# A change to a kernel

A Trainium2 kernel in raw Bass. Each change is traced through the code before it is run; then its result is given, and at the end why.

## The inputs

From the reference program:

~~~python
D_MODEL = 1024
BATCH = 1
SEQ = 256
DEPTH = 2
DEC_BATCH = 8
DEC_SEQ = 8
PAST_LEN = 256
PAGE_SIZE = 128
N_EVEN = (DEPTH + 1) // 2
N_ODD = DEPTH // 2
MOBA_HEADS = 8
MOBA_HEAD_DIM = 64
MOBA_BLOCK = 256
MOBA_TOPK = 3
QUERY_BLOCK = 128
ROPE_THETA = 10000.0
HG_HEADS = 4
HG_DK = 128
HG_DV = 128
HG_CHUNK = 64
LRU_WIDTH = D_MODEL
LRU_HEADS = 4
LRU_BLOCK = LRU_WIDTH // LRU_HEADS
CONV_WIDTH = 4
LRU_C = 8.0
N_GROUPS = 4
EXPERTS_PER_GROUP = 4
N_EXPERTS = N_GROUPS * EXPERTS_PER_GROUP
EXPERT_TOPK = 2
EXPERT_FF = D_MODEL // 2
NORM_EPS = 1e-6
MOBA_WIDTH = MOBA_HEADS * MOBA_HEAD_DIM
HG_KEY_WIDTH = HG_HEADS * HG_DK
HG_VAL_WIDTH = HG_HEADS * HG_DV
EVEN_SPLITS = (MOBA_WIDTH, 2 * MOBA_WIDTH, 3 * MOBA_WIDTH,
               3 * MOBA_WIDTH + HG_KEY_WIDTH,
               3 * MOBA_WIDTH + 2 * HG_KEY_WIDTH,
               3 * MOBA_WIDTH + 2 * HG_KEY_WIDTH + HG_VAL_WIDTH)
EVEN_IN_WIDTH = 3 * MOBA_WIDTH + 2 * HG_KEY_WIDTH + 2 * HG_VAL_WIDTH
~~~

The reference program's inputs, by name, type and shape:

~~~text
x_prompt: float32 [1, 256, 1024]
x_sample: float32 [8, 8, 1024]
c_prompt: float32 [1, 1024]
c_sample: float32 [8, 1024]
cache_k: float32 [1, 20, 128, 8, 64]
cache_v: float32 [1, 20, 128, 8, 64]
state_hgrn: float32 [1, 8, 4, 128, 128]
state_conv: float32 [1, 8, 3, 1024]
state_lru: float32 [1, 8, 1024]
page_table: int32 [8, 2]
ada_w: float32 [2, 1024, 6144]
ada_b: float32 [2, 6144]
norm_mix: float32 [2, 1024]
norm_ffn: float32 [2, 1024]
norm_final: float32 [1024]
w_in_even: float32 [1, 1024, 3584]
w_out_even: float32 [1, 1024, 1024]
hg_lower_bounds: float32 [2, 512]
hg_norm_w: float32 [1, 128]
w_in_odd: float32 [1, 1024, 2048]
conv_w: float32 [1, 4, 1024]
conv_b: float32 [1, 1024]
lru_wa: float32 [1, 4, 256, 256]
lru_ba: float32 [1, 1024]
lru_wx: float32 [1, 4, 256, 256]
lru_bx: float32 [1, 1024]
lru_lambda: float32 [1, 1024]
w_out_odd: float32 [1, 1024, 1024]
router_group_w: float32 [2, 1024, 4]
router_group_b: float32 [2, 4]
router_expert_w: float32 [2, 1024, 16]
router_expert_b: float32 [2, 16]
moe_w1: float32 [2, 16, 1024, 512]
moe_w3: float32 [2, 16, 1024, 512]
moe_w2: float32 [2, 16, 512, 1024]
~~~

## The kernel

This version passes the check below. Parts that the changes do not touch are left out, as marked.

~~~python
from contextlib import ExitStack
import numpy as np
import concourse.bass as bass
from concourse import mybir
P = 128
D = 1024
DT = D // P
NP_TOK, NS_SEQ, S_LEN = 256, 8, 8
NS_TOK = NS_SEQ * S_LEN
T = NP_TOK + NS_TOK
NSEQ = 1 + NS_SEQ
TT = 3
TROWS = (128, 128, 64)
HEADS, DH = 8, 64
PAIRS = HEADS // 2
HG = 4
CH = 8
NCHUNK = T // CH
PAGE = 128
PAST_PAGES = 2
GROUPS, EPG = 4, 4
NE = GROUPS * EPG
FF = 512
FT = FF // P
CONV = 4
N_PHYS = 20
EPS = 1e-6
SCALE = DH ** -0.5
FAR = -1e30
WIN = 72
SLOTS = 128
NOWHERE = 1000.0
PIECE = 4096
RING = 4
ADA_PIECES = 12
ADA_LAGS = 2
ADA_BESIDE = (1, 1, 1, 1, 1, 1, 1, 1, 0, 0)
ADA_HEADS = ADA_PIECES - ADA_LAGS - sum(ADA_BESIDE)
AT_ADA = 0
AT_EVEN = ADA_PIECES
AT_ADA1 = AT_EVEN + 4
AT_QKV = AT_ADA1 + ADA_PIECES - ADA_HEADS
AT_ADA_LATE = AT_QKV + 3
AT_EVEN_OUT = AT_ADA_LATE + ADA_HEADS
AT_MOE = (AT_EVEN_OUT + 2, AT_EVEN_OUT + 2 + 3 * NE + 7)
AT_ODD = AT_MOE[0] + 3 * NE
AT_LRU = AT_ODD + 4
AT_ODD_OUT = AT_LRU + 1
N_PIECES = AT_MOE[1] + 3 * NE
W1, W3, W2 = (0, 2, 5, 8), (1, 4, 7, 10), (3, 6, 9, 11)
assert AT_ODD_OUT + 2 == AT_MOE[1] and N_PIECES % RING == 0 and ADA_PIECES % RING == 0
C_ADAB = 0
C_NMIX = C_ADAB + 96
C_NFFN = C_NMIX + 16
C_NFIN = C_NFFN + 16
C_LB = C_NFIN + 8
C_HGW = C_LB + 8
C_CONVW = C_HGW + 1
C_CONVB = C_CONVW + 32
C_BA = C_CONVB + 8
C_BX = C_BA + 8
C_LAM = C_BX + 8
N_COLS = C_LAM + 8
K_ID = 0
K_COS = K_ID + P
K_SIN = K_COS + TT * DH
K_MP = K_SIN + TT * DH
K_MS = K_MP + 384
K_CM = K_MS + 256
K_RANK = K_CM + 4
K_EPS = K_RANK + 4
K_TRI = K_EPS + 1
K_IOTA = K_TRI + P
K_SGN = K_IOTA + P
K_OFF = K_SGN + NE
N_CONST = K_OFF + NE
ALU = mybir.AluOpType
ACT = mybir.ActivationFunctionType
F32 = mybir.dt.float32
BF16 = mybir.dt.bfloat16
AX = mybir.AxisListType.X
class Chain:
    def __init__(self, eng, sem):
        self.eng, self.sem, self.n, self.it, self.per = eng, sem, 0, None, 0
    def enter(self, it, per):
        self.it, self.per, self.start = it, per, self.n
    def leave(self, trips):
        assert self.n - self.start == self.per, (self.n - self.start, self.per)
        self.n, self.it = self.start + self.per * trips, None
    def __call__(self, ins):
        ins.then_inc(self.sem, 1)
        self.n += 1
        self.eng.wait_ge(self.sem, self.n if self.it is None else self.it * self.per + self.n)
def build(nc, I, O):
    ctx = ExitStack()
    with ctx:
        sems = {}
        def sem(name):
            if name not in sems:
                sems[name] = ctx.enter_context(nc.semaphore(name))
            return sems[name]
        def sb(name, *shape, dt=F32):
            return ctx.enter_context(nc.sbuf_tensor(name, list(shape), dt))
# ... lines 104 to 121 left out
        SCR = 24064
        scr = sb("scr", P, SCR)
        banks = ctx.enter_context(nc.psum_tensor("banks", [P, 8, 512], F32))
        ps = [banks[:, b, :] for b in range(8)]
        sadd = sb("sadd", P, 2, NS_TOK)
        def carve(at, *shape):
            n = int(np.prod(shape))
            assert at + n <= SCR, (at, n)
            v = scr[:, at:at + n]
            if len(shape) == 1:
                return v
            names = "abcd"[:len(shape)]
            return v.rearrange(f"p ({' '.join(names)}) -> p {' '.join(names)}",
                               **{c: s for c, s in zip(names, shape)})
        ident = const[:, K_ID:K_ID + P]
        B = HG * T
# ... lines 138 to 147 left out
        S_END = carve(12 * B, NSEQ, HG, P)
        S_ST = carve(12 * B + NSEQ * 512, 8, HG, P)
# ... lines 150 to 156 left out
        QX = carve(7168, PAIRS, NS_SEQ, 64)
        KV = [carve(at, 2, 2, 512) for at in (9216, 11264, 12 * B, 12 * B + 2048)]
# ... lines 159 to 168 left out
        def mrow(j):
            return (mrow0 if j < ADA_PIECES else mrow1 if j < 2 * ADA_PIECES - ADA_HEADS else mrow2)[:, j % 2, :]
        def ada_bank(j):
            return (j % 2, 2) if j < ADA_PIECES else (4, 5) if j < 2 * ADA_PIECES - ADA_HEADS else (6, 7)
# ... lines 173 to 190 left out
        sel = carve(472, TT, NE)
        fits = carve(520, 16)
        yacc = carve(4840, DT, T)
        cdiag = carve(600, TT, P)
        cb = carve(1000, 2, T)
        sig = carve(1640, 2, T)
        act = carve(2280, 2, FT, T)
        pick0 = carve(600, TT, 4, WIN)
        pick = carve(22400, TT * 4 * WIN // 2).bitcast(BF16)\
            .rearrange("p (t e n) -> p t e n", t=TT, e=4)
        rest = carve(21312, D)
        spread = carve(1464, 2, TT, SLOTS)
        now = carve(2232, 2, TT, 4)
        back = carve(2256, T)
        sg = carve(2576, 2, FT, WIN)
        utok = carve(7400, TT, D)
        uparts = carve(15848, 3 * TT * D // 2).bitcast(BF16).rearrange("p (i t n) -> p i t n", i=3, t=TT)
        acts = carve(10472, 4, FT, SLOTS)
        xe = carve(12520, DT, 4, WIN)
        ye = carve(14824, 2, 512)
        def shift(s):
            l, w = s // 2, s % 2
            return mods[:, l, 24 * w:24 * w + 8, :]
        def gate(s):
            l, w = s // 2, s % 2
            return mods[:, l, 24 * w + 16:24 * w + 24, :]
        block = ctx.enter_context(nc.Block())
        @block.sync
        def _(sp):
            for s in range(RING):
                sp.dma_start(ring[s][:, :], I["w"][s, :, :]).then_inc(sem(f"piece_in{s}"), 16)
            with sp.Fori(1, N_PIECES // RING) as r:
                for s in range(RING):
                    sp.wait_ge(sem(f"piece_used{s}"), r)
                    sp.dma_start(ring[s][:, :], I["w"][r * RING + s, :, :]).then_inc(sem(f"piece_in{s}"), 16)
        @block.gpsimd
        def _(pool):
# ... lines 228 to 248 left out
            def zero(l):
                pool.wait_ge(sem("u_ready"), 2 * l + 2)
                pool.memset(yacc, 0.0).then_inc(sem("zeroed"), 1)
                pool.memset(acts, 0.0).then_inc(sem("zeroed"), 1)
            psteps = Chain(pool, sem("pool_step"))
            def split(l):
                for t, r in enumerate(TROWS):
                    u = rest[0:r, :]
                    if TT * l + t:
                        pool.wait_ge(sem("utok_split"), TT * l + t)
                    pool.wait_ge(sem("utok_ev"), 6 * l + 2 * t + 2)
                    psteps(pool.tensor_tensor(u, utok[0:r, t, :], uparts[0:r, 0, t, :], ALU.subtract))
                    psteps(pool.tensor_copy(uparts[0:r, 1, t, :], u))
                    psteps(pool.tensor_tensor(u, u, uparts[0:r, 1, t, :], ALU.subtract))
                    pool.tensor_copy(uparts[0:r, 2, t, :], u).then_inc(sem("utok_split"), 1)
            pool.wait_ge(sem("kv_stored"), 64)
            zero(0)
# ... lines 266 to 277 left out
        def _(e):
            def loads(*which):
                for name, dst in which:
                    e.dma_start(dst, I[name]).then_inc(sem(f"{name}_in"), 16)
# ... lines 282 to 296 left out
            def router(l):
                for n, (dst, src) in enumerate(((rt[:, :, 4:8], rt[:, :, 0:4]), (rt[:, :, 41:42], rt[:, :, 40:41]))):
                    e.wait_ge(sem("rexp_in"), 2 * l + n + 1)
                    e.activation(dst, src, ACT.Exp).then_inc(sem("rexp_out"), 1)
            def dense(l):
                def expert(n, it=None):
                    for f in range(FT):
                        k = n * FT + f
                        base = 0 if it is None else it * (4 * FT)
                        e.wait_ge(sem(f"h1_ps{l}"), base + k + 1)
                        if it is not None or k >= 2:
                            e.wait_ge(sem(f"h13_used{l}"), base + k - 1)
                        e.activation(sig[:, f % 2, :], ps[2 * (f % 2)][:, 0:T], ACT.Sigmoid)\
                            .then_inc(sem(f"sg_ready{l}"), 1)
                for n in range(4):
                    expert(n)
                with e.Fori(1, 4) as it:
                    for n in range(4):
                        expert(n, it)
            def routed(l):
                def four(it=None):
                    def k(x, per):
                        return x if it is None else it * per + x
                    for d in range(DT):
                        e.wait_ge(sem(f"xe_ps{l}"), k(d + 1, DT))
                        e.copy(xe[:, d, :, :], ps[5 + d % 2][:, 0:4 * WIN].rearrange("p (e n) -> p e n", e=4))\
                            .then_inc(sem(f"xe_ev{l}"), 1)
                    for n in range(4):
                        e.wait_ge(sem(f"h1_ps{l}"), k(n + 1, 4))
                        if it is not None or n >= 2:
                            e.wait_ge(sem(f"act_in{l}"), k(n - 1, 4))
                        e.activation(sg[:, n % 2, :, :], ps[2 + n % 2][:, 0:FT * WIN].rearrange("p (f n) -> p f n", f=FT),
                                     ACT.Sigmoid).then_inc(sem(f"sg_ready{l}"), 1)
                        if n >= 2:
# ... lines 331 to 348 left out
            def ada_row(j, trips=None):
                k = 0 if trips is None else trips * RING
                e.wait_ge(sem("ada_ps"), k + j + 1)
                if trips is not None or j >= 2:
                    e.wait_ge(sem("ada_turned"), k + j - 1)
                e.copy(mrow(j), ps[ada_bank(j)[0]][0:NSEQ, :]).then_inc(sem("ada_row"), 1)
# ... lines 355 to 401 left out
            e.activation(aT, rT, ACT.Exp).then_inc(sem("a_ready"), 1)
            e.activation(t1, rT, ACT.Tanh, scale=-1.0).then_inc(sem("a_ready"), 1)
# ... lines 404 to 412 left out
        def _(pe):
            mm = pe.matmul
            def piece(n, rounds=None):
                v = 16 * (n // RING + 1)
                pe.wait_ge(sem(f"piece_in{n % RING}"), v if rounds is None else rounds * 16 + v)
            gone = []
            def used(n):
                gone.append(n % RING)
            def group(out, pairs, first=True, final=True):
                for i, (a, b) in enumerate(pairs):
                    last = mm(out, a, b, start=(first and i == 0), stop=(final and i == len(pairs) - 1))
                    if gone and i < len(pairs) - 1:
                        last.then_inc(sem(f"piece_used{gone.pop(0)}"), 1)
                return last
            def norm(n):
                for c in range(2):
                    pe.wait_ge(sem("sq_ready"), 2 * n + c + 1)
                for t, rows in enumerate(TROWS):
                    last = group(ps[7][0:rows, t:t + 1],
                                 [(tmp[:, k, P * t:P * t + rows], ones[:, 0:1]) for k in range(DT)])
                last.then_inc(sem("sumsq_ready"), 1)
                pe.wait_ge(sem("rdiag_ready"), n + 1)
                for t, rows in enumerate(TROWS):
                    last = mm(ps[6][:, P * t:P * t + rows], ones[0:rows, :], diag[0:rows, t, 0:rows],
                              start=True, stop=True)
                last.then_inc(sem("rstd_ready"), 1)
            def project(at, src, name, n0=0, src_tiles=DT):
                piece(at)
                for m in range(4):
                    n = n0 + m
                    if n >= 4:
                        pe.wait_ge(sem(f"{name}_ev"), n - 3)
                    last = group(ps[n % 4][:, 0:T],
                                 [(w8[at % RING][:, k, P * m:P * m + P], src[:, k, :]) for k in range(DT)])
                    last.then_inc(sem(f"{name}_ps"), 1)
                used(at)
            pe.wait_ge(sem("cT_in"), 16)
            def ada_product(j, at, trips=None):
                k = 0 if trips is None else trips * RING
                bank = ps[ada_bank(j)[0]]
                piece(at, trips)
                if j >= ADA_PIECES:
                    pe.wait_ge(sem("ada_row"), j)
                elif trips is not None or j >= 2:
                    pe.wait_ge(sem("ada_row"), k + j - 1)
                group(bank[0:NSEQ, :], [(cT[:, kk, :], w8[at % RING][:, kk, :]) for kk in range(DT)])\
                    .then_inc(sem("ada_ps"), 1)
                used(at)
            def ada_turn(j, trips=None):
                k = 0 if trips is None else trips * RING
                pe.wait_ge(sem("ada_row"), k + j + 1)
                if trips is not None or j >= 1:
                    pe.wait_ge(sem("ada_ev"), k + j)
                bank = ps[ada_bank(j)[1]]
                for m in range(4):
                    last = mm(bank[:, NSEQ * m:NSEQ * m + NSEQ], mrow(j)[:, P * m:P * m + P],
                              ident[0:NSEQ, 0:NSEQ], start=True, stop=True)
                last.then_inc(sem("ada_turned"), 1)
# ... lines 471 to 488 left out
            for d in range(CH):
                if d == 1:
                    pe.wait_ge(sem("ada_row"), ADA_PIECES + 1)
                X = (xlag, xlag2)[d % 2]
# ... lines 493 to 500 left out
            def turn(t, which=(0, 1)):
                rows = TROWS[t]
                if t == 0:
                    pe.wait_ge(sem("ktil_ready"), 1)
                for n in which:
                    src = (suf, prj[:, 8:12, :])[n]
                    if 2 * t + n >= 1:
                        pe.wait_ge(sem("turn_ev"), 2 * t + n)
                    for h in range(HG):
                        last = pe.transpose(ps[7][0:rows, P * h:P * h + P], src[:, h, P * t:P * t + rows], ident)
                    last.then_inc(sem("turn_ps"), 1)
# ... lines 512 to 526 left out
            def outputs(G):
                if G < 8:
                    pe.wait_ge(sem("chain"), 2 * G + 2)
                if G >= 1:
                    pe.wait_ge(sem("inter_ev"), G)
                for c in range(4):
                    j = 4 * G + c
                    for h in range(HG):
                        S = S_ST[:, j % 8, h, :] if G < 8 else S_END[:, j - 31, h, :]
                        last = mm(ps[6][:, 32 * h + 8 * c:32 * h + 8 * c + 8], S, prj[:, h, 8 * j:8 * j + 8],
                                  start=True, stop=True)
                last.then_inc(sem("inter_ps"), 1)
# ... lines 539 to 597 left out
            def prompt_scores(h):
                p, e = h // 2, 64 * (h % 2)
                if h >= 2:
                    pe.wait_ge(sem("pmask_done"), h - 1)
                o = ps[h % 2]
                mm(o[:, 0:128], qT[e:e + 64, p, 0:128], kTn[e:e + 64, p, 0:128], start=True, stop=True)
                mm(o[:, 128:384], qT[e:e + 64, p, 128:256], kTn[e:e + 64, p, 0:256], start=True, stop=True)\
                    .then_inc(sem("pscore_ps"), 1)
# ... lines 606 to 670 left out
            def project_out(at, src, name):
                for i in range(2):
                    project(at + i, src, name, 4 * i)
            pe.wait_ge(sem("spv_ev"), 4)
            project_out(AT_EVEN_OUT, mixT, "res0")
            def router(l):
                pe.wait_ge(sem("u_ready"), 2 * l + 2)
                if l == 0:
                    pe.wait_ge(sem("rw_in"), 16)
                    pe.wait_ge(sem("rb_in"), 16)
                for t, rows in enumerate(TROWS):
                    last = group(ps[5][0:rows, 20 * t:20 * t + 20],
                                 [(uT[:, k, P * t:P * t + rows], rw[:, l, k, :]) for k in range(DT)]
                                 + [(ones[0:1, 0:rows], rb[0:1, l, :])])
                last.then_inc(sem("logits_ps"), 1)
            def dense(l):
                def expert(n, it=None):
                    at1, at3, at2 = (AT_MOE[l] + w[n] for w in (W1, W3, W2))
                    r3 = None if it is None else it * 3
                    def k(v, per):
                        return v if it is None else it * (4 * per) + v
                    pe.wait_ge(sem(f"cdiag_ready{l}"), k(n + 1, 1))
                    for t, rows in enumerate(TROWS):
                        last = mm(ps[7][:, P * t:P * t + rows], ones[0:rows, :], cdiag[0:rows, t, 0:rows],
                                  start=True, stop=True)
                    last.then_inc(sem(f"cb_ps{l}"), 1)
                    piece(at1, r3)
                    piece(at3, r3)
                    for f in range(FT):
                        g = FT * n + f
                        if it is not None or g >= 2:
                            pe.wait_ge(sem(f"h13_used{l}"), k(g - 1, FT))
                        for i, at in enumerate((at1, at3)):
                            w = w8[at % RING]
                            last = group(ps[2 * (f % 2) + i][:, 0:T],
                                         [(w[:, kk, P * f:P * f + P], uT[:, kk, :]) for kk in range(DT)])
                            if f == FT - 1:
                                used(at)
                        last.then_inc(sem(f"h1_ps{l}"), 1)
                    piece(at2, r3)
                    pe.wait_ge(sem(f"act_ready{l}"), k(FT * (n + 1), FT))
                    for m in range(DT):
                        g = DT * n + m
                        if it is not None or g >= 3:
                            pe.wait_ge(sem(f"out_ev{l}"), k(g - 2, DT))
                        last = group(ps[4 + m % 3][:, 0:T],
                                     [(w4[at2 % RING][:, f, P * m:P * m + P], act[:, n % 2, f, :]) for f in range(FT)])
                        last.then_inc(sem(f"out_ps{l}"), 1)
                    used(at2)
                for n in range(4):
                    expert(n)
                with pe.Fori(1, 4) as it:
                    for n in range(4):
                        expert(n, it)
                group(ps[7][:, 0:1], [(ones[:, :], ones[:, 0:1])] * 2)
# ... lines 726 to 741 left out
            def routed(l):
                def four(it=None):
                    def k(x, per):
                        return x if it is None else it * per + x
# ... lines 746 to 749 left out
                    if later:
                        pe.wait_ge(sem("utok_split"), TT * (l + 1))
                    else:
                        pe.wait_ge(sem("utok_ev"), 6 * l + 6)
                    for d in range(DT):
                        if later or d >= 2:
                            pe.wait_ge(sem(f"xe_ev{l}"), k(d - 1, DT))
                        last = group(ps[5 + d % 2][:, 0:4 * WIN].rearrange("p (e n) -> p e n", e=4),
                                     [(uparts[0:r, i, t, P * d:P * d + P], pick[0:r, t, :, :])
                                      for t, r in enumerate(TROWS) for i in range(3)] if later else
                                     [(utok[0:r, t, P * d:P * d + P], pick0[0:r, t, :, :]) for t, r in enumerate(TROWS)])
                        last.then_inc(sem(f"xe_ps{l}"), 1)
                    pe.wait_ge(sem(f"xe_ev{l}"), k(DT, DT))
                    def hidden(e, at, bank, name):
                        piece(at, r3)
                        if name == "h1" and (later or e >= 2):
                            pe.wait_ge(sem(f"act_in{l}"), k(e - 1, 4))
                        if name == "h3" and (later or e >= 1):
                            pe.wait_ge(sem(f"act_in{l}"), k(e, 4))
                        for f in range(FT):
                            last = group(ps[bank][:, WIN * f:WIN * f + WIN],
                                         [(w8[at % RING][:, kk, P * f:P * f + P], xe[:, kk, e, :]) for kk in range(DT)])
                        last.then_inc(sem(f"{name}_ps{l}"), 1)
                        used(at)
                    def outputs_of(e):
                        at, pair = at2[e], e // 2
                        piece(at, r3)
                        if e % 2 == 0 and (later or pair >= 1):
                            pe.wait_ge(sem(f"ye_evv{l}"), k(pair, 2))
                            pe.wait_ge(sem(f"ye_eva{l}"), k(pair, 2))
                        pe.wait_ge(sem(f"act_in{l}"), k(e + 1, 4))
                        for half in range(2):
                            last = group(ps[5 + half], [(acts[:, e, f, :], w4[at % RING][:, f, 512 * half:512 * half + 512])
                                                        for f in range(FT)], first=(e % 2 == 0), final=(e % 2 == 1))
                        if e % 2:
                            last.then_inc(sem(f"ye_ps{l}"), 1)
                        used(at)
                    def scatter(pair):
                        pe.wait_ge(sem(f"spread_ready{l}"), k(pair + 1, 2))
                        if later or pair >= 1:
                            pe.wait_ge(sem(f"out_ev{l}"), k(8 * pair - 2, 16))
                        for t, r in enumerate(TROWS):
                            last = group(ps[1][:, P * t:P * t + r], [(spread[0:r, i, t, :], ident[0:r, 0:r]) for i in range(2)])
                        last.then_inc(sem(f"back_ps{l}"), 1)
                        pe.wait_ge(sem(f"ye_evv{l}"), k(pair + 1, 2))
                        pe.wait_ge(sem(f"ye_eva{l}"), k(pair + 1, 2))
                        pe.wait_ge(sem(f"back_ev{l}"), k(pair + 1, 2))
                        for d in range(DT):
                            if d >= 3:
                                pe.wait_ge(sem(f"out_ev{l}"), k(8 * pair + d - 2, 16))
                            elif d < 2 and (later or pair >= 1):
                                pe.wait_ge(sem(f"out_ev{l}"), k(8 * pair + d - 1, 16))
                            mm(ps[(7, 0, 1)[d % 3]][:, 0:T], ye[:, d // 4, P * (d % 4):P * (d % 4) + P], back,
                               start=True, stop=True).then_inc(sem(f"out_ps{l}"), 1)
                    hidden(0, at1[0], 2, "h1")
                    hidden(0, at3[0], 4, "h3")
                    hidden(1, at1[1], 3, "h1")
                    outputs_of(0)
                    hidden(1, at3[1], 4, "h3")
                    hidden(2, at1[2], 2, "h1")
                    outputs_of(1)
                    hidden(2, at3[2], 4, "h3")
                    scatter(0)
                    hidden(3, at1[3], 3, "h1")
                    outputs_of(2)
                    hidden(3, at3[3], 4, "h3")
                    outputs_of(3)
                    scatter(1)
                four()
                with pe.Fori(1, 4) as it:
                    four(it)
            def experts(l):
                slots(l)
                pe.wait_ge(sem("over_ready"), l + 1)
                over = pe.value_load(over_i[0:1, 0:1], min_val=0, max_val=T)
                before = list(gone)
                with pe.If(over > 0):
                    dense(l)
                after = list(gone)
                gone[:] = before
                with pe.Else():
                    routed(l)
                assert gone == after
            norm(1)
            router(0)
            experts(0)
            norm(2)
            pe.wait_ge(sem("u_ready"), 3)
            for i in range(4):
                project(AT_ODD + i, uT, "odd", 4 * i)
            pe.wait_ge(sem("conv_ready"), CONV)
            piece(AT_LRU)
            wl = ring[AT_LRU % RING][:, :].rearrange("p (g h k n) -> p g h k n", g=2, h=4, k=2)
            for m in range(16):
                g, h, j = m // 8, m % 8 // 2, m % 2
                if m >= 4:
                    pe.wait_ge(sem("lru_ev"), m - 3)
                last = group(ps[4 + m % 4][:, 0:T], [(wl[:, g, h, k, P * j:P * j + P], xc[:, 2 * h + k, :]) for k in range(2)])
                last.then_inc(sem("lru_ready"), 1)
            used(AT_LRU)
            pe.wait_ge(sem("odd_mix_ready"), 1)
            project_out(AT_ODD_OUT, xc, "res1")
            norm(3)
            router(1)
            experts(1)
            norm(4)
            assert not gone
        @block.vector
        def _(v):
            step = Chain(v, sem("v_step"))
            tt, ts, stt, cp = v.tensor_tensor, v.tensor_scalar, v.scalar_tensor_tensor, v.tensor_copy
            MUL, ADD, SUB, MAX, MIN, EQ, GE = ALU.mult, ALU.add, ALU.subtract, ALU.max, ALU.min, ALU.is_equal, ALU.is_ge
            def over(ap, n, axis=2):
                s = list(ap.shape)
                return ap.unsqueeze(axis).broadcast_to(s[:axis] + [n] + s[axis:])
            def bt(x):
                return x.rearrange("p (b t) -> p b t", t=S_LEN)
            def bt3(x):
                return x.rearrange("p m (b t) -> p m b t", t=S_LEN)
            def norm_roots(n):
                v.wait_ge(sem("rms_ready"), 2 * n + 2)
                step(v.reciprocal(stat[:, 4:6], stat[:, 0:2]))
                step(v.reciprocal(stat[0:64, 6:7], stat[0:64, 2:3]))
                for t, rows in enumerate(TROWS):
                    last = ts(diag[0:rows, t, :], ident[0:rows, :], stat[0:rows, 4 + t:5 + t], None, MUL)
                last.then_inc(sem("rdiag_ready"), 1)
                v.wait_ge(sem("rstd_ready"), n + 1)
                step(tt(tmp[:, :, :], hT[:, :, :], over(ps[6][:, 0:T], DT, 1), MUL))
            def norm(n):
                if n:
                    norm_roots(n)
                if n == 4:
                    for m in range(DT):
                        last = ts(uT[:, m, :], tmp[:, m, :], cols[:, C_NFIN + m:C_NFIN + m + 1], None, MUL)
                    last.then_inc(sem("y_ready"), 1)
                    return
                for m in range(DT):
                    ts(uT[:, m, 0:NP_TOK], tmp[:, m, 0:NP_TOK], gain[:, n, m, 0:1], shift(n)[:, m, 0:1], MUL, ADD)
                step(tt(bt3(uT[:, :, NP_TOK:T]), bt3(tmp[:, :, NP_TOK:T]), over(gain[:, n, :, 1:NSEQ], S_LEN, 3), MUL))
                tt(bt3(uT[:, :, NP_TOK:T]), bt3(uT[:, :, NP_TOK:T]), over(shift(n)[:, :, 1:NSEQ], S_LEN, 3), ADD)\
                    .then_inc(sem("u_ready"), 1)
            def residual(n, name):
                for m in range(DT):
                    v.wait_ge(sem(f"{name}_ps"), m + 1)
                    src = ps[m % 4]
                    step(tt(bt(sadd[:, m % 2, :]), bt(src[:, NP_TOK:T]), over(gate(n)[:, m, 1:NSEQ], S_LEN), MUL))
                    stt(hT[:, m, 0:NP_TOK], src[:, 0:NP_TOK], gate(n)[:, m, 0:1], hT[:, m, 0:NP_TOK], MUL, ADD)\
                        .then_inc(sem(f"{name}_ev"), 1)
                    last = tt(hT[:, m, NP_TOK:T], hT[:, m, NP_TOK:T], sadd[:, m % 2, :], ADD)
                last.then_inc(sem("h_ready"), 1)
            def top1(src, m, eq, c, oh):
                step(v.tensor_reduce(rt[:, :, m:m + 1], src, AX, MAX))
                step(tt(rt[:, :, eq:eq + 4], src, rt[:, :, m:m + 1].broadcast_to([P, TT, 4]), GE))
                step(tt(rt[:, :, eq:eq + 4], rt[:, :, eq:eq + 4], over(const[:, K_RANK:K_RANK + 4], TT, 1), MUL))
                step(v.tensor_reduce(rt[:, :, c:c + 1], rt[:, :, eq:eq + 4], AX, MAX))
                step(tt(rt[:, :, oh:oh + 4], rt[:, :, eq:eq + 4], rt[:, :, c:c + 1].broadcast_to([P, TT, 4]), EQ))
            def router(l):
                if l == 0:
                    v.wait_ge(sem("kv_stored"), 64)
                step(v.memset(lg, 0.0))
                v.memset(comb[:, :, NE:NE + 4], 0.0)
                v.wait_ge(sem("logits_ps"), l + 1)
                cp(lg[:, 0:2, :], ps[5][:, 0:40].rearrange("p (t n) -> p t n", t=2))
                step(cp(lg[0:64, 2, :], ps[5][0:64, 40:60]))
                top1(lg[:, :, 0:4], 8, 12, 16, 20)
                tt(rt[:, :, 0:4], lg[:, :, 0:4], rt[:, :, 8:9].broadcast_to([P, TT, 4]), SUB).then_inc(sem("rexp_in"), 1)
                for g in range(GROUPS):
                    last = tt(rt[:, :, 24 + 4 * g:28 + 4 * g], lg[:, :, 4 + 4 * g:8 + 4 * g],
                              rt[:, :, 20 + g:21 + g].broadcast_to([P, TT, 4]), MUL)
                step(last)
                step(tt(rt[:, :, 24:32], rt[:, :, 24:32], rt[:, :, 32:40], ADD))
                step(tt(rt[:, :, 44:48], rt[:, :, 24:28], rt[:, :, 28:32], ADD))
                top1(rt[:, :, 44:48], 48, 12, 16, 52)
                step(stt(rt[:, :, 56:60], rt[:, :, 52:56], FAR, rt[:, :, 44:48], MUL, ADD))
                top1(rt[:, :, 56:60], 60, 12, 16, 64)
                tt(rt[:, :, 40:41], rt[:, :, 60:61], rt[:, :, 48:49], SUB).then_inc(sem("rexp_in"), 1)
                v.wait_ge(sem("rexp_out"), 2 * l + 2)
                step(v.tensor_reduce(rt[:, :, 9:10], rt[:, :, 4:8], AX, ADD))
                step(ts(rt[:, :, 10:11], rt[:, :, 41:42], 1.0, None, ADD))
                step(tt(rt[:, :, 10:11], rt[:, :, 10:11], rt[:, :, 9:10], MUL))
                step(v.reciprocal(rt[:, :, 68:69], rt[:, :, 10:11]))
                step(tt(rt[:, :, 69:70], rt[:, :, 68:69], rt[:, :, 41:42], MUL))
                tt(rt[:, :, 52:56], rt[:, :, 52:56], rt[:, :, 68:69].broadcast_to([P, TT, 4]), MUL)
                step(tt(rt[:, :, 64:68], rt[:, :, 64:68], rt[:, :, 69:70].broadcast_to([P, TT, 4]), MUL))
                step(tt(rt[:, :, 72:76], rt[:, :, 52:56], rt[:, :, 64:68], ADD))
                for g in range(GROUPS):
                    last = tt(comb[:, :, 4 * g:4 * g + 4], rt[:, :, 72:76],
                              rt[:, :, 20 + g:21 + g].broadcast_to([P, TT, 4]), MUL)
                step(last)
            def slots(l):
                sgn, off = const[:, K_SGN:K_SGN + NE], const[:, K_OFF:K_OFF + NE]
                slots_ = slot[:, :, 0:NE]
                step(ts(sel, comb[:, :, 0:NE], 0.0, None, ALU.is_gt))
                v.memset(slot, 0.0).then_inc(sem("sel_ready"), 1)
                v.wait_ge(sem("sel_ready"), l + 1)
                v.wait_ge(sem("pos_ps"), l + 1)
                cp(slot[:, 0:2, 0:NE], ps[6][:, 0:2 * NE].rearrange("p (t n) -> p t n", t=2))
                step(cp(slot[0:64, 2, 0:NE], ps[6][0:64, 2 * NE:3 * NE]))
                v.tensor_reduce(fits[0:1, 0:1], ps[6][0:1, 64:64 + NE], AX, MAX)
                v.tensor_reduce(fits[0:1, 4:12], ps[6][0:1, 64:64 + NE].rearrange("p (a b) -> p a b", b=2), AX, ADD)
                step(tt(slots_, slots_, over(sgn, TT, 1), MUL))
                step(v.tensor_reduce(fits[0:1, 1:2], fits[0:1, 4:12], AX, MAX))
                ts(fits[0:1, 0:1], fits[0:1, 0:1], -float(WIN), None, ADD)
                ts(fits[0:1, 1:2], fits[0:1, 1:2], -float(SLOTS), None, ADD)
                step(tt(slots_, slots_, over(off, TT, 1), ADD))
                step(ts(fits[0:1, 2:3], fits[0:1, 0:1], fits[0:1, 1:2], None, MAX))
                step(tt(slots_, slots_, sel, MUL))
                ts(over_i[0:1, 0:1], fits[0:1, 2:3], 0.0, None, MAX).then_inc(sem("over_ready"), 1)
                step(ts(slots_, slots_, -NOWHERE, None, ADD))
            def routed(l):
                link = Chain(v, sem(f"expert_step{l}"))
                iota = const[:, K_IOTA:K_IOTA + SLOTS]
                def picks(after=None):
                    at = slice(0, 4) if after is None else bass.ds(after * 4 + 4, 4)
                    cp(now[:, 0, :, :], slot[:, :, at])
                    link(cp(now[:, 1, :, :], comb[:, :, at]))
                    for e in range(4):
                        w = iota[:, 0:WIN] if e % 2 == 0 else iota[:, SLOTS - WIN:SLOTS]
                        last = tt((pick0 if after is None else pick)[:, :, e, :], over(w, TT, 1), now[:, 0, :, e:e + 1].broadcast_to([P, TT, WIN]), EQ)
                    last.then_inc(sem(f"pick_ready{l}"), 1)
                def four(it=None):
                    def k(x, per):
                        return x if it is None else it * per + x
                    later = it is not None
                    def spread_pair(pair):
                        if later or pair >= 1:
                            v.wait_ge(sem(f"back_ps{l}"), k(pair, 2))
                        for i in range(2):
                            for t, r in enumerate(TROWS):
                                e = 2 * pair + i
                                last = ts(spread[0:r, i, t, :], iota[0:r, :], now[0:r, 0, t, e:e + 1],
                                          now[0:r, 1, t, e:e + 1], EQ, MUL)
                        last.then_inc(sem(f"spread_ready{l}"), 1)
                    def gated(e):
                        lo = 0 if e % 2 == 0 else SLOTS - WIN
                        a, s = acts[:, e, :, lo:lo + WIN], sg[:, e % 2, :, :]
                        h1, h3 = (ps[b][:, 0:FT * WIN].rearrange("p (f n) -> p f n", f=FT) for b in (2 + e % 2, 4))
                        v.wait_ge(sem(f"sg_ready{l}"), k(e + 1, 4))
                        link(tt(s, s, h1, MUL))
                        v.wait_ge(sem(f"h3_ps{l}"), k(e + 1, 4))
                        tt(a, s, h3, MUL).then_inc(sem(f"act_in{l}"), 1)
                    def half_out(pair):
                        v.wait_ge(sem(f"ye_ps{l}"), k(pair + 1, 2))
                        cp(ye[:, 0, :], ps[5][:, :]).then_inc(sem(f"ye_evv{l}"), 1)
                    def gather_out(pair):
                        v.wait_ge(sem(f"back_ps{l}"), k(pair + 1, 2))
                        cp(back, ps[1][:, 0:T]).then_inc(sem(f"back_ev{l}"), 1)
                    def add_out(pair):
                        for d in range(DT):
                            v.wait_ge(sem(f"out_ps{l}"), k(8 * pair + d + 1, 16))
                            tt(yacc[:, d, :], yacc[:, d, :], ps[(7, 0, 1)[d % 3]][:, 0:T], ADD).then_inc(sem(f"out_ev{l}"), 1)
                    spread_pair(0)
                    gated(0)
                    gated(1)
                    half_out(0)
                    gated(2)
                    gather_out(0)
                    add_out(0)
                    spread_pair(1)
                    gated(3)
                    picks(0 if it is None else it)
                    half_out(1)
                    gather_out(1)
                    add_out(1)
                    v.wait_ge(sem(f"out_ev{l}"), k(16, 16))
                picks()
                four()
                with v.Fori(1, 4) as it:
                    link.enter(it - 1, 5)
                    four(it)
                    link.leave(3)
            def experts(l):
                slots(l)
                v.wait_ge(sem("zeroed"), 2 * l + 2)
                v.wait_ge(sem("over_ready"), l + 1)
                full = v.value_load(over_i[0:1, 0:1], min_val=0, max_val=T)
                with v.If(full > 0):
                    dense(l)
                with v.Else():
                    routed(l)
                n = 2 * l + 1
                for m in range(DT):
                    stt(hT[:, m, 0:NP_TOK], yacc[:, m, 0:NP_TOK], gate(n)[:, m, 0:1], hT[:, m, 0:NP_TOK], MUL, ADD)
                step(tt(bt3(yacc[:, :, NP_TOK:T]), bt3(yacc[:, :, NP_TOK:T]), over(gate(n)[:, :, 1:NSEQ], S_LEN, 3), MUL))
                tt(hT[:, :, NP_TOK:T], hT[:, :, NP_TOK:T], yacc[:, :, NP_TOK:T], ADD).then_inc(sem("h_ready"), 1)
            def dense(l):
                step = Chain(v, sem(f"expert_step{l}"))
                def expert(n, it=None):
                    def k(x, per):
                        return x if it is None else it * (4 * per) + x
                    if it is not None or n >= 1:
                        v.wait_ge(sem(f"cb_ps{l}"), k(n, 1))
                    for t, rows in enumerate(TROWS):
                        c = comb[0:rows, t, n:n + 1] if it is None else comb[0:rows, t, bass.ds(it * 4 + n, 1)]
                        last = ts(cdiag[0:rows, t, :], ident[0:rows, :], c, None, MUL)
                    last.then_inc(sem(f"cdiag_ready{l}"), 1)
                    v.wait_ge(sem(f"cb_ps{l}"), k(n + 1, 1))
                    step(cp(cb[:, n % 2, :], ps[7][:, 0:T]))
                    for f in range(FT):
                        v.wait_ge(sem(f"sg_ready{l}"), k(FT * n + f + 1, FT))
                        s, h1, h3 = sig[:, f % 2, :], ps[2 * (f % 2)][:, 0:T], ps[2 * (f % 2) + 1][:, 0:T]
                        a = act[:, n % 2, f, :]
                        step(tt(a, s, h1, MUL))
                        tt(a, a, h3, MUL).then_inc(sem(f"h13_used{l}"), 1)
                        v.wait_ge(sem(f"h13_used{l}"), k(FT * n + f + 1, FT))
                        tt(a, a, cb[:, n % 2, :], MUL).then_inc(sem(f"act_ready{l}"), 1)
                    for m in range(DT):
                        v.wait_ge(sem(f"out_ps{l}"), k(DT * n + m + 1, DT))
                        tt(yacc[:, m, :], yacc[:, m, :], ps[4 + m % 3][:, 0:T], ADD).then_inc(sem(f"out_ev{l}"), 1)
                    v.wait_ge(sem(f"out_ev{l}"), k(DT * (n + 1), DT))
                for n in range(4):
                    expert(n)
                with v.Fori(1, 4) as it:
                    step.enter(it - 1, 4 * (1 + FT))
                    for n in range(4):
                        expert(n, it)
                    step.leave(3)
            v.wait_ge(sem("cols_in"), 16)
            v.wait_ge(sem("const_in"), 16)
            tt(stat[:, 12:16], cols[:, C_LB:C_LB + 4], cols[:, C_LB + 4:C_LB + 8], SUB).then_inc(sem("lb_in"), 1)
            flat_mods = mods[:, :, :, :].rearrange("p l m b -> p (l m) b")
            def ada(j, trips=None):
                at = 4 * j if trips is None else trips * (4 * RING) + 4 * j
                v.wait_ge(sem("ada_turned"), j + 1 if trips is None else trips * RING + (j + 1))
                tt(flat_mods[:, bass.ds(at, 4), :],
                   ps[ada_bank(j)[1]][:, 0:4 * NSEQ].rearrange("p (m b) -> p m b", b=NSEQ),
                   over(cols[:, bass.ds(at + C_ADAB, 4)], NSEQ), ADD).then_inc(sem("ada_ev"), 1)
            def gains(l):
                v.wait_ge(sem("ada_ev"), ADA_PIECES * (l + 1))
                for w in range(2):
                    c = (C_NMIX, C_NFFN)[w] + 8 * l
                    last = stt(gain[:, 2 * l + w, :, :], mods[:, l, 24 * w + 8:24 * w + 16, :], 1.0,
                               over(cols[:, c:c + 8], NSEQ), ADD, MUL)
                step(last)
            for j in range(RING):
                if j == RING - 2:
                    norm_roots(0)
                ada(j)
            with v.Fori(1, ADA_PIECES // RING) as it:
                for j in range(RING):
                    ada(j, it)
            gains(0)
            norm(0)
            for n in range(16):
                v.wait_ge(sem("prj_ps"), n + 1)
                cp(prj[:, n, :], ps[n % 4][:, 0:T]).then_inc(sem("prj_ev"), 1)
            v.wait_ge(sem("lb_ready"), 1)
            v.wait_ge(sem("hsig_ready"), 3)
            v.wait_ge(sem("prj_ev"), 16)
            step(ts(stat[:, 28:32], stat[:, 8:12], -1.0, 1.0, MUL, ADD))
            tt(prj[:, 0:4, :], prj[:, 0:4, :], xlag, MUL)
            tt(prj[:, 12:16, :], prj[:, 12:16, :], wlag[0], MUL)
            for h in range(HG):
                last = ts(prj[:, 4 + h, :], tlag[:, h, :], stat[:, 28 + h:29 + h], stat[:, 8 + h:9 + h], MUL, ADD)
            step(last)
            q_, f_, v_ = prj[:, 0:4, :], prj[:, 4:8, :], prj[:, 8:12, :]
            def c8(x):
                return x.rearrange("p h (c t) -> p (h c) t", t=CH)
            def lag_out(d):
                v.wait_ge(sem("lag_ps"), d + 1)
                s = banks[:, 4 * (d % 2):4 * (d % 2) + 4, 0:NCHUNK * (CH - d)].rearrange("p h (c t) -> p h c t", t=CH - d)
                vals = v_.rearrange("p h (c t) -> p h c t", t=CH)[:, :, :, 0:CH - d]
                dst = (oB if d == 0 else tlag).rearrange("p h (c t) -> p h c t", t=CH)[:, :, :, d:CH]
                last = tt(dst, s, vals, MUL)
                last.then_inc(sem("lag_ev"), 1)
                v.wait_ge(sem("lag_ev"), d + 1)
                if d:
                    step(tt(c8(oB)[:, :, d:CH], c8(oB)[:, :, d:CH], c8(tlag)[:, :, d:CH], ADD))
            step(ts(kf, f_, -1.0, 1.0, MUL, ADD))
            for d in range(CH):
                X, W, W0 = (xlag, xlag2)[d % 2], wlag[d % 2], (wlag[(d + 1) % 2] if d > 1 else kf)
                if d >= 2:
                    v.wait_ge(sem("lag_ps"), d - 1)
                if d == 0:
                    tt(X, q_, kf, MUL).then_inc(sem("xlag_ready"), 1)
                else:
                    step(tt(c8(W)[:, :, d:CH], c8(f_)[:, :, d:CH], c8(W0)[:, :, d - 1:CH - 1], MUL))
                    tt(c8(X)[:, :, d:CH], c8(q_)[:, :, d:CH], c8(W)[:, :, d:CH], MUL).then_inc(sem("xlag_ready"), 1)
                if d >= 1:
                    lag_out(d - 1)
            lag_out(CH - 1)
            cp(c8(pre)[:, :, 0:1], c8(f_)[:, :, 0:1])
            step(v.memset(c8(suf)[:, :, CH - 1:CH], 1.0))
            for i in range(1, CH):
                j = CH - 1 - i
                tt(c8(pre)[:, :, i:i + 1], c8(pre)[:, :, i - 1:i], c8(f_)[:, :, i:i + 1], MUL)
                step(tt(c8(suf)[:, :, j:j + 1], c8(suf)[:, :, j + 1:j + 2], c8(f_)[:, :, j + 1:j + 2], MUL))
            tt(suf, suf, kf, MUL)
            tt(q_, q_, pre, MUL)
            for h in range(HG):
                last = v.memset(S_ST[:, 0, h, :], 0.0)
            last.then_inc(sem("ktil_ready"), 1)
            v.wait_ge(sem("ktil_ready"), 1)
            v.wait_ge(sem("s0_in"), 16)
            def turn(t):
                rows = TROWS[t]
                v.wait_ge(sem("turn_ps"), 2 * t + 1)
                cp(ktok[0:rows, t % 2, :], ps[7][0:rows, :]).then_inc(sem("turn_ev"), 1)
                v.wait_ge(sem("turn_ps"), 2 * t + 2)
                for c in range(4):
                    last = ts(vexp[0:rows, t % 2, c, :], ps[7][0:rows, :], const[0:rows, K_CM + c:K_CM + c + 1], None, MUL)
                last.then_inc(sem("turn_ev"), 1)
            def chain(G):
                for half in range(2):
                    u = 2 * G + half
                    v.wait_ge(sem("upd_ps"), u + 1)
                    for c in (2 * half, 2 * half + 1):
                        j = 4 * G + c
                        if G < 8:
                            if c == 3 and G >= 1:
                                v.wait_ge(sem("inter_ps"), G)
                            elif G >= 2:
                                v.wait_ge(sem("inter_ps"), G - 1)
                        elif c == 0:
                            v.wait_ge(sem("inter_ps"), G + 1)
                        for h in range(HG):
                            S = S_ST[:, j % 8, h, :] if G < 8 else S_END[:, j - 31, h, :]
                            So = (S_END[:, 0, h, :] if j == 31 else S_ST[:, (j + 1) % 8, h, :]) if G < 8 else S
                            U = ps[2 * (u % 2) + h // 2][:, 256 * (h % 2) + P * (c % 2):256 * (h % 2) + P * (c % 2) + P]
                            last = stt(So, S, pre[:, h, 8 * j + 7:8 * j + 8], U, MUL, ADD)
                        if c % 2 == 0:
                            step(last)
                    last.then_inc(sem("chain"), 1)
                    v.wait_ge(sem("chain"), u + 1)
            def inter(G):
                v.wait_ge(sem("inter_ps"), G + 1)
                tt(oB[:, :, 32 * G:32 * G + 32], oB[:, :, 32 * G:32 * G + 32],
                   ps[6][:, 0:128].rearrange("p (h n) -> p h n", h=HG), ADD).then_inc(sem("inter_ev"), 1)
            turn(0)
            ada(ADA_PIECES)
            beside = ADA_PIECES + ADA_LAGS
            for G in range(NCHUNK // 4):
                if G < 8:
                    chain(G)
                if G % 4 == 1 and G // 4 + 1 < TT:
                    turn(G // 4 + 1)
                for _ in range(ADA_BESIDE[G]):
                    ada(beside - 1)
                    beside += 1
                inter(G)
                if G >= 8:
                    chain(G)
            ada(beside - 1)
            v.wait_ge(sem("orms_ready"), 2)
            step(v.reciprocal(stat[:, 32:40], stat[:, 16:24]))
            step(v.reciprocal(stat[0:64, 40:44], stat[0:64, 24:28]))
            for t, rows in enumerate(TROWS):
                for h in range(HG):
                    c = 32 + 4 * t + h
                    last = ts(odiag[0:rows, t, h, :], ident[0:rows, :], stat[0:rows, c:c + 1], None, MUL)
            last.then_inc(sem("odiag_ready"), 1)
            v.wait_ge(sem("orstd_ready"), 1)
            step(stt(tlag, oB, cols[:, C_HGW:C_HGW + 1], banks[:, 0:4, 0:T], MUL, MUL))
            tt(mixT[:, 4:8, :], tlag, prj[:, 12:16, :], MUL).then_inc(sem("hgrn_done"), 1)
            v.wait_ge(sem("hgrn_done"), 1)
            v.memset(QX, 0.0)
            for n in range(9):
                t, rows = n % 3, TROWS[n % 3]
                v.wait_ge(sem("qkv_ps"), n + 1)
                src = ps[n % 6][0:rows, :]
                if n >= 6:
                    cp(vtok[0:rows, t, :], src).then_inc(sem("qkv_ev"), 1)
                    continue
                x = src.rearrange("p (h d) -> p h d", d=DH)
                a = rt1[0:rows, :].rearrange("p (h d) -> p h d", d=DH)
                b = rt2[0:rows, :].rearrange("p (h d) -> p h d", d=DH)
                cos = const[0:rows, K_COS + DH * t:K_COS + DH * t + DH]
                sin = const[0:rows, K_SIN + DH * t:K_SIN + DH * t + DH]
                tt(a, x, over(cos, HEADS, 1), MUL)
                tt(b[:, :, 0:32], x[:, :, 32:64], over(sin[:, 0:32], HEADS, 1), MUL)
                step(tt(b[:, :, 32:64], x[:, :, 0:32], over(sin[:, 32:64], HEADS, 1), MUL))
                dst = (qtok, ktk)[n // 3][0:rows, t, :]
                tt(dst, rt1[0:rows, :], rt2[0:rows, :], ADD).then_inc(sem("qkv_ev"), 1)
                v.wait_ge(sem("qkv_ev"), n + 1)
            for n in range(9, 15):
                w, t = (n - 9) // 3, n % 3
                rows = TROWS[t]
                v.wait_ge(sem("qkv_ps"), n + 1)
                cp(qkT[:, w, :, P * t:P * t + rows], ps[n % 6][:, :].rearrange("p (a n) -> p a n", a=4)[:, :, 0:rows])\
                    .then_inc(sem("qkv_ev"), 1)
            v.wait_ge(sem("qkv_ev"), 15)
            for p in range(PAIRS):
                for e in range(2):
                    last = cp(QX[64 * e:64 * e + 64, p, :, 16 * p + 8 * e:16 * p + 8 * e + 8],
                              bt(qkT[64 * e:64 * e + 64, 0, p, NP_TOK:T]))
            last.then_inc(sem("qx_ready"), 1)
            def prompt_front(h):
                s = sm[:, h % 2, :]
                v.wait_ge(sem("pscore_ps"), h + 1)
                x = sc[:, h % 2, :]
                stt(x, ps[h % 2][:, 0:384], SCALE, const[:, K_MP:K_MP + 384], MUL, ADD).then_inc(sem("pmask_done"), 1)
                v.wait_ge(sem("pmask_done"), h + 1)
                v.tensor_reduce(s[:, 2:3], x[:, 0:128], AX, MAX)
                step(v.tensor_reduce(s[:, 3:4], x[:, 128:384], AX, MAX))
                ts(s[:, 0:2], s[:, 2:4], -1.0, None, MUL).then_inc(sem("pmax_ready"), 1)
            def prompt_scale(h):
                s, x = sm[:, h % 2, :], sc[:, h % 2, :]
                v.wait_ge(sem("pexp_ready"), 2 * h + 2)
                step(v.reciprocal(s[:, 6:8], s[:, 4:6]))
                ts(x[:, 0:128], x[:, 0:128], s[:, 6:7], None, MUL)
                ts(x[:, 128:384], x[:, 128:384], s[:, 7:8], None, MUL).then_inc(sem("p_ready"), 1)
            def prompt_turned(h):
                v.wait_ge(sem("pT_ps"), h + 1)
                if h >= 2:
                    v.wait_ge(sem("ppv_ps"), h - 1)
                cp(pT[:, h % 2, :], ps[2 + h % 2][:, 0:384]).then_inc(sem("pT_ready"), 1)
            def prompt_out(p):
                v.wait_ge(sem("ppv_ps"), 2 * p + 2)
                cp(mixT[:, p, 0:NP_TOK], ps[4 + p % 2][:, 0:NP_TOK]).then_inc(sem("ppv_ev"), 1)
# ... lines 1259 to 1271 left out
            def sample_front(s):
                m, x = sm[:, s % 2, :], sc[:, s % 2, 0:320]
                v.wait_ge(sem("sscore_ps"), s + 1)
                ts(x[:, 0:256], ps[s % 2][:, 0:256], SCALE, None, MUL)
                stt(x[:, 256:320], ps[s % 2][:, 256:320], SCALE, const[:, K_MS + 64 * s:K_MS + 64 * s + 64], MUL, ADD)\
                    .then_inc(sem("smask_done"), 1)
                v.wait_ge(sem("smask_done"), s + 1)
                step(v.tensor_reduce(m[:, 2:3], x, AX, MAX))
                ts(m[:, 0:1], m[:, 2:3], -1.0, None, MUL).then_inc(sem("smax_ready"), 1)
# ... lines 1281 to 1309 left out
            L = [lsp[:, i, :] for i in range(6)]
# ... lines 1311 to 1337 left out
            v.wait_ge(sem("odd_ev"), 16)
            c = float(np.sqrt(2.0 / np.pi))
            step(tt(t1, gT, gT, MUL))
            step(ts(t1, t1, 0.044715 * c, c, MUL, ADD))
# ... lines 1342 to 1363 left out
            v.wait_ge(sem("a_ready"), 1)
            step(tt(hs, aT, aT, MUL))
            v.wait_ge(sem("a_ready"), 2)
# ... lines 1367 to 1385 left out
_OUTS = {"yT": (P, DT, T), "k": (T, 512), "v": (T, 512), "hgrn": (P, NSEQ, HG, P),
         "convT": (P, DT, NSEQ, 3), "lruT": (P, DT, NSEQ)}
def shape_constants():
    f = np.float32
    K = np.zeros((P, N_CONST), f)
# ... lines 1391 to 1393 left out
    pos = np.concatenate([np.arange(NP_TOK), np.tile(PAST_PAGES * PAGE + np.arange(S_LEN), NS_SEQ)]).astype(f)
# ... lines 1395 to 1418 left out
def kernel(**a):
# ... lines 1420 to 1422 left out
    def feat(x):
        return np.ascontiguousarray(x.reshape(x.shape[0], -1, P).transpose(2, 1, 0))
    def columns(x):
        return x.reshape(-1, P).T
    def pieces(w, n):
        k = w.shape[0] // P
        return w.reshape(k, P, -1, n).transpose(2, 1, 0, 3).reshape(-1, P, k * n)
# ... lines 1430 to 1457 left out
    I = {k[3:]: nc.dram_tensor(k, x.shape, mybir.dt.from_np(x.dtype), kind="ExternalInput").ap() for k, x in arrays.items()}
    O = {k: nc.dram_tensor(f"out_{k}", s, F32, kind="ExternalOutput").ap() for k, s in _OUTS.items()}
# ... lines 1460 to 1466 left out
    C = np.ascontiguousarray
# ... lines 1468 to 1472 left out
~~~

## The check

Each version is built for the chip and then run in the instruction-level simulator with its race detector on. The run must end, and the outputs must be finite and agree with the reference within bounds. A version can fail by a data race, a semaphore race, a deadlock, NaN or inf, wrong values, a read of memory that it has not written, or a refusal by the build. The simulator fills memory that was never written with NaN and refuses most reads of bytes that still belong to an earlier tile.

## Change 1, to the kernel above

~~~diff
--- before.py
+++ after.py
@@ -949,7 +949,7 @@
                 v.tensor_reduce(fits[0:1, 4:12], ps[6][0:1, 64:64 + NE].rearrange("p (a b) -> p a b", b=2), AX, ADD)
                 step(tt(slots_, slots_, over(sgn, TT, 1), MUL))
                 step(v.tensor_reduce(fits[0:1, 1:2], fits[0:1, 4:12], AX, MAX))
-                ts(fits[0:1, 0:1], fits[0:1, 0:1], -float(WIN), None, ADD)
+                ts(fits[0:1, 0:1], fits[0:1, 0:1], -float(10), None, ADD)
                 ts(fits[0:1, 1:2], fits[0:1, 1:2], -float(SLOTS), None, ADD)
                 step(tt(slots_, slots_, over(off, TT, 1), ADD))
                 step(ts(fits[0:1, 2:3], fits[0:1, 0:1], fits[0:1, 1:2], None, MAX))
@@ -1034,6 +1034,7 @@
                 tt(hT[:, :, NP_TOK:T], hT[:, :, NP_TOK:T], yacc[:, :, NP_TOK:T], ADD).then_inc(sem("h_ready"), 1)
             def dense(l):
                 step = Chain(v, sem(f"expert_step{l}"))
+                v.wait_ge(sem("utok_split"), TT * (l + 1))
                 def expert(n, it=None):
                     def k(x, per):
                         return x if it is None else it * (4 * per) + x
~~~

### Trace

1. The diff, hunk by hunk.
   - Hunk 1, vector `slots(l)`: `fits[0:1, 0:1]` becomes the largest expert count minus 10, not minus `WIN` (72). It feeds `over_i`, the branch value on every engine that branches.
   - Hunk 2, vector `dense(l)`: adds `v.wait_ge(sem("utok_split"), TT * (l + 1))`, 3 for layer 0 and 6 for layer 1.

2. Which branch runs now? With T = 320 tokens, top 2 and 16 experts, the mean count is 640 / 16 = 40. The maximum is therefore at least 40 and `fits` at least 30, so `over > 0` in both layers. `dense` runs and `routed` never does. The immediate is an ordinary fp32 scalar, so its legality is unchanged. All branches test the same `over_i`. `dense` covers every token for every expert, so the lower threshold cannot drop a token.

3. Can the new wait hang? Pool's `split(l)` increments `utok_split` three times, waiting on `utok_ev` for 6l+2, 6l+4 and 6l+6. Its calls and the `utok_ev` increments are in left-out lines. Printed lines count cumulatively: `TT * l + t` in `split` and `TT * (l + 1)` in PE's routed wait. Those fit one split per layer, and 3 and 6 are the matching totals. Pool's `zero(l)` needs `u_ready` 2l+2, reached before the router. No printed edge makes a split depend on dense progress.

4. What would be unordered without the wait? Pool reads `utok` (7400..10472) and writes `uparts` (15848..20456) and `rest` (21312..22336). Dense uses `cdiag` 600..984, `cb` 1000..1640, `sig` 1640..2280, `act` 2280..4840 and `yacc` 4840..7400. None overlaps. Later odd-layer scratch could overlap, but vector's `h_ready` now follows the wait, so norm 2 and everything after follow the split.

5. Could PE overwrite a bank that still holds a utok evacuation? PE's first dense write, to `ps[7]`, waits on `cdiag_ready`. Vector issues that after `utok_split`, which pool raises after `utok_ev` 6l+6. That chain orders the evacuations before all dense writes.

6. Do hidden banks rotate safely? PE waits `h13_used` for g-1: g=2 waits 1, and in trip 1 g=0 waits 15, so products 0..14 are consumed. The bank pair reused was last used by product 14. In trip 3, g=15 waits 62, covering product 61. `sig` uses the same k-1 rule on ScalarE. Vector touches h1 only after `sg_ready`, so the two readers do not meet in a bank.

7. Does the output rotation 4,5,6 break at an expert boundary? At g=8, m=0 reuses bank 4 from g=6, yet `out_ev` is awaited only to 6. By itself that is one short. However, PE first waits `act_ready` 8 for expert 1, which vector raises after its wait for `out_ev` 8. The gap is closed. Within an expert, g-2 covers g-3 exactly.

8. `cdiag` is rewritten after `cb_ps` n. `ps[7]` is rewritten only after vector has stepped the previous `cb` copy. `act[n % 2]` returns two experts later, after all eight `out_ps` were awaited. The closing `ps[7][:, 0:1]` group also follows that copy.

9. Chain counts: each expert steps once for `cb` and four times for products, so 20 for four experts. `enter(it - 1, 20)` starts at 20. Trip 1 waits 21..40 and trip 3 waits 61..80. `leave` checks 20.

10. Does the ring starve? Expert 0 uses pieces 0,1,3 with 2 resident. Expert 1 uses 2,4,6; slot of 2 is released in the f=3 h3 group, so 6 can load. Expert 2 uses 5,7,9 and expert 3 uses 8,10,11. Each release is popped by the next multi-product group, and the final dummy group pops the last. Twelve pieces are three rounds, matching `it * 3`. The Trainium skill page "TensorE: Matmul & The Clock Gate" says matmuls complete in program order, so a later matmul's increment covers the reads.

11. Values: `yacc` is zeroed (`zeroed` 2l+2) before the branch. `comb` is zero for unselected experts. Only rows 0:64 of tile 2 enter, so no unwritten row enters. Every `group` in `dense` begins with `start`.

12. Forecast: no printed fault remains. The riskiest access is pool's split work and the utok evacuation beside dense and its successors, closed by the added wait. The residual risk is the unseen pool body and storage lifetimes behind `act`. The forecast is a pass by the dense path, more slowly.

Verdict before the run: it passes the check (chance of passing: 85 in 100).

### Result

The version passed the check.

## Why change 1 passed

A near version failed with a data race:

~~~text
RaceCondition: Single-core race (core 0)
WRITE(scr) without proper synchronization with prior op WRITE(scr) which is Pool instruction #58, but this WRITE is only synchronized with Pool instructions through #57.
Prior Instruction I-382 :  PL TensorCopy wait:S[pool_step]>=9 out=[dt.bfloat16@scr_set+39888:[[48128, 64], [1, 1024]]] in=[dt.float32@scr_set+21312:[[24064, 64], [1, 1024]]]  update:S[utok_split]++1
Current Instruction I-9178 : DVE TensorTensor wait:S[a_ready]>=1 out=[dt.float32@scr_set+18136:[[24064, 128], [1, 2560]]] in=[dt.float32@scr_set+13016:[[24064, 128], [1, 2560]], dt.float32@scr_set+13016:[[24064, 128], [1, 2560]]] op=AluOpType.mult  update:S[v_step]++1
~~~

From that version to this one:

~~~diff
--- before.py
+++ after.py
@@ -1035,4 +1035,5 @@
             def dense(l):
                 step = Chain(v, sem(f"expert_step{l}"))
+                v.wait_ge(sem("utok_split"), TT * (l + 1))
                 def expert(n, it=None):
                     def k(x, per):
~~~

Replacing `WIN` by 10 makes `over_i` positive: 16 experts share 640 choices, so some count is at least 40. Both layers therefore take `dense`. The routed path contained PE's `pe.wait_ge(sem("utok_split"), TT * (l + 1))`, whose order reached vector through `xe_ps` and its followers. The printed dense code has no such edge, so Pool's last split copy could still be running when layer 1 reuses scratch.

The near version, without the added wait, shows this. Pool's copy I-382 waits `pool_step>=9`, which is three steps for each of three tiles. It is thus the last layer 0 copy into `uparts[0:r, 2, t, :]`, at bf16 39888, or fp32 columns 19944 to 20456. Vector's I-9178 squares 2560 columns into 18136 to 20696 after `a_ready>=1`, which matches `step(tt(hs, aT, aT, MUL))`. The ranges overlap, and the message says vector was synchronised only through Pool #57, not #58.

`v.wait_ge(sem("utok_split"), TT * (l + 1))` waits for 3 in layer 0. Every third increment comes from such a last copy, so all later vector work follows it. Both the wait and I-9178 are on vector. The rule comes from the message: a write over another engine's write needs an ordering edge. The chip was not run.

The trace in hindsight. The forecast was right. Step 4 decided it: dense scratch does not overlap `uparts` at 15848 to 20456, while "Later odd-layer scratch could overlap", and the wait puts that work after the split. It did not name the later write, which the message gives as 18136 to 20696.

The recounted values hold: waits 15 and 62 in step 6, `act_ready` 8 closing the short wait in step 7, and chain values 21 to 40 and 61 to 80 in step 9.

Step 3 rested on the left-out calls of `split` and increments of `utok_ev`. The pass settles that the wait is met in the simulator. Step 2 took unprinted branch code on trust, and the run found no hang or race there.

To carry over. When a changed threshold moves execution to another branch, list the waits that only the old branch made, and check that helper work started before the branch is still ordered before the scratch is reused after it.
